# A change to a kernel

A Trainium2 kernel in raw Bass. Each change is traced through the code before it is run; then its result is given, and at the end why.

## The inputs

From the reference program:

~~~python
D_MODEL = 1024
BATCH = 1
SEQ = 512
DEPTH = 2
BLOCK = 128
EPS = 1e-6
HEAD_DIM = 64
SB_HEADS = 8
SW_HEADS = 8
SW_KV_HEADS = 2
SW_GROUP = SW_HEADS // SW_KV_HEADS
WINDOW = 128
SB_WIDTH = SB_HEADS * HEAD_DIM
SW_Q_WIDTH = SW_HEADS * HEAD_DIM
SW_KV_WIDTH = SW_KV_HEADS * HEAD_DIM
EVEN_SPLITS = [SB_WIDTH, SB_WIDTH, SB_WIDTH, SW_Q_WIDTH, SW_KV_WIDTH, SW_KV_WIDTH]
EVEN_IN_WIDTH = sum(EVEN_SPLITS)
EVEN_OUT_WIDTH = SB_WIDTH + SW_Q_WIDTH
REL_BUCKETS = 32
REL_MAX_DIST = 128
MLA_HEADS = 16
MLA_NOPE_DIM = 64
MLA_ROPE_DIM = 32
MLA_V_DIM = 64
MLA_Q_RANK = 384
MLA_KV_RANK = 256
MLA_DOWN_WIDTH = MLA_Q_RANK + MLA_KV_RANK + MLA_ROPE_DIM
ROPE_THETA = 10000.0
FFN_HIDDEN = -(-8 * D_MODEL // (3 * 256)) * 256
N_EVEN = (DEPTH + 1) // 2
N_ODD = DEPTH // 2
F32 = jnp.float32
DEPTH_2 = 1
MIX_DIM = D_MODEL
RWKV_HEADS = 8
RWKV_HEAD_DIM = 64
RWKV_DIM = RWKV_HEADS * RWKV_HEAD_DIM
LORA_W = 64
LORA_A = 64
LORA_G = 128
DIFF_HEADS = 4
DIFF_HEAD_DIM = 64
Q_BLOCK = 128
def setup_inputs(seed=0):
    out = dict(first_inputs(seed))
    for name, value in second_inputs(seed + 1).items():
        if name != "x":
            out[name + "_2"] = value
    return out
def setup_inputs(seed=0):
    import zlib
    import numpy as np
    out = dict(_drawn_inputs(seed))
    spreads = {}
    factors = {'even_sinks': 2.958,
     'mla_q_norm': 8.0,
     'mla_kv_norm': 7.014,
     'k_k_2': 8.0,
     'ln_x_b_2': 5.959,
     'lambda_q1_2': 4.301,
     'lambda_k1_2': 4.157,
     'lambda_q2_2': 5.789,
     'conv_b_2': 3.486}
    for name, (base, spread) in spreads.items():
        noise = np.random.default_rng([zlib.crc32(name.encode()), seed]).standard_normal(out[name].shape)
        drawn = base * np.exp(spread * noise) if base else spread * noise
        out[name] = __import__('jax').numpy.asarray(drawn.astype(out[name].dtype))
    for name, factor in factors.items():
        out[name] = (out[name] * factor).astype(out[name].dtype)
    return out
~~~

## The kernel

This version passes the check below. Parts that the changes do not touch are left out, as marked.

~~~python
from contextlib import ExitStack
import math
import numpy as np
import concourse.bass as bass
from concourse import mybir
F32 = mybir.dt.float32
F32R = mybir.dt.float32r
BF16 = mybir.dt.bfloat16
I32 = mybir.dt.int32
ACT = mybir.ActivationFunctionType
ALU = mybir.AluOpType
AX = mybir.AxisListType
P = 128
SEQ = 512
# ... lines 15 to 24 left out
CH = 64
NCH = SEQ // CH
LAM_INIT = 0.8 - 0.6
BL = 32
UW = 2048
CONST_COLS = {}
# ... lines 31 to 37 left out
        at = sum(c.shape[1] for c in cols)
# ... lines 39 to 126 left out
    first = {}
# ... lines 128 to 137 left out
def build(nc, d, out, scratch, stages):
    units, first = units_of(stages, d)
# ... lines 140 to 142 left out
    for n, (name, tiles) in enumerate(NORMS):
# ... lines 144 to 155 left out
    with ExitStack() as ctx:
        def sb(name, shape, dt=F32):
# ... lines 158 to 164 stand in the diff
        identR = sb("identR", [P, P], F32R)
        identB = sb("identB", [P, P], BF16)
# ... lines 167 to 181 left out
        def C(name):
            at, n = CONST_COLS[name]
            return con[:, at:at + n]
        ident = C("ident")
# ... lines 186 to 274 left out
        at_on = sem("at_on")
# ... lines 276 to 311 left out
        rw_keys = sem("rw_keys")
        rw_zero = sem("rw_zero")
        rw_rk = sem("rw_rk")
# ... lines 315 to 317 left out
        rw_a = sem("rw_a")
# ... lines 319 to 323 left out
        inv_late = sem("inv_late")
        rw_vbd = sem("rw_vbd")
        rw_bq = sem("rw_bq")
        rw_al = sem("rw_al")
        rw_a2 = sem("rw_a2")
        rw_am = sem("rw_am")
        rw_turn = sem("rw_turn")
        rw_tok = sem("rw_tok")
        rw_t = sem("rw_t")
        rw_tl = sem("rw_tl")
        rw_xx = sem("rw_xx")
        rw_xt = sem("rw_xt")
        rw_p = sem("rw_p")
        rw_pc = sem("rw_pc")
        rw_u = sem("rw_u")
        rw_uc = sem("rw_uc")
        rw_s = sem("rw_s")
        rw_st = sem("rw_st")
        rw_y = sem("rw_y")
        rw_yc = sem("rw_yc")
# ... lines 344 to 351 left out
        NS = region(1024, 2, 512)
# ... lines 353 to 380 left out
        SBL = [region(1280) for _ in range(3)] + [otok_e.rearrange("p a b -> p (a b)")[:, 0:1280]]
# ... lines 382 to 384 left out
        QL_AT = [sb_at + 1280 + 512 * t for t in range(3)] + [1280]
        SBL_AT = [sb_at + 3072 + 1280 * i for i in range(3)] + [otok_at]
        def sb_tile(n, lower=False):
            at = (qa_at, ka_at)[n // 4] + 512 * (n % 4)
            if lower:
                at = QL_AT[n] if n < 4 else base0 + 512 * (n - 4)
# ... lines 391 to 427 left out
        kk = region(4 * SEQ, 4, SEQ)
        vv = region(4 * SEQ, 4, SEQ)
        aa = region(4 * SEQ, 4, SEQ)
# ... lines 431 to 439 left out
        KRr, KRk = rr, sgw
        KRrk = arena[:, base1:base1 + 8 * SEQ].rearrange("p (a t s) -> p a t s", a=2, t=4)
# ... lines 442 to 458 left out
        KV = region(512, 2, 4, CH)
        KKtok = region(512, 2, 4, CH)
        Vc = region(4 * CH, 4, CH)
        Toff = region(4 * BL, 4, BL)
        taken[0] = base2 + 4096
        late_xt = region(2048)
        AR = region(1024, 2, 2, 4 * CH)
        S = region(512, 2, 4, CH)
        XTbd = [x.rearrange("p (a b) -> p a b", b=P) for x in (under_split[:, 4096:6144], late_xt)]
        Pn, U = (NS[:, i, 0:4 * CH].rearrange("p (a b) -> p a b", b=CH) for i in range(2))
        taken[0] = base0
        Aq = region(NCH * 4 * BL, NCH * 4, BL)
        bonus_in = region(4 * CH, 4, CH)
        VAtok = region(1024, 2, 2, 4, CH)
# ... lines 473 to 518 left out
        ATT = {}
# ... lines 520 to 522 left out
        ATT["diff"] = dict(groups=causal_groups(), heads=8, dv=128,
                           q=lambda h: qd[0:66, h, :], k=lambda h: kd[0:66, h, :],
                           v=lambda h, j: vd[j][:, 128 * (h // 2):128 * (h // 2) + 128], scale=0.125, mask=True)
        ATT["diff"].update(g0=48, h0=0, list=[(h, i, tiles) for h in range(8)
                                              for i, tiles in enumerate(ATT["diff"]["groups"])])
# ... lines 528 to 622 left out
        SCORE = (0, 1, 2, 7)
# ... lines 624 to 634 left out
        def chunk(n):
            return slice(n * CH, (n + 1) * CH)
        def base_of(h):
# ... lines 638 to 655 stand in the diff
        ABANK = (7, 5, 7, 6)
        PRE = (4, 5, 7, 4, 5, 7, 4, 5)
        TURN_BANK = (0, 1, 0, 1, 6, 7, 0, 1)
        EVEN_OUT = ((0, 7), (2, 2), (1, 7), (3, 2))
# ... lines 660 to 663 left out
        SBOFF = {0: 0, 1: 512, 3: 896, 2: 1024}
        SBANK = {0: (0, 0), 1: (1, 0), 3: (1, 384), 2: (2, 0)}
        SBSET = ((4, 5, 6), (0, 1, 2))
# ... lines 667 to 671 left out
        def _(sp):
            sp.dma_start(con[:, 0:2 * P], d["const_cols"][:, 0:2 * P]).then_inc(setup_loaded, 16)
# ... lines 674 to 762 left out
        def _(pool):
            links = [0]
            def link(ins):
                links[0] += 1
                ins.then_inc(pool_link, 1)
                pool.wait_ge(pool_link, links[0])
# ... lines 769 to 794 left out
            for s in stages:
# ... lines 796 to 802 left out
                if s == "ffn2":
                    sum_squares("post")
                    at = vcol["ln_ffn_post_2"]
# ... lines 806 to 817 left out
                if s == "mix2":
# ... lines 819 to 842 left out
                    for s in range(BL - 1):
# ... lines 844 to 849 left out
                        last = pool.tensor_tensor(to, to, fresh, ALU.subtract)
                        if s < BL - 2:
                            link(last)
                    last.then_inc(inv_solved, 1)
# ... lines 854 to 856 left out
                    g0 = ATT["diff"]["g0"]
# ... lines 858 to 860 left out
                    pool.wait_ge(rw_keys, 4)
# ... lines 862 to 868 stand in the diff
                        pool.wait_ge(rw_bq, c + 1)
                    def value_rows(c):
                        if c >= 1:
                            pool.wait_ge(rw_turn, 2 * c - 1)
                        pool.tensor_copy(Vc, vv[:, :, chunk(c)]).then_inc(rw_vbd, 1)
                        pool.wait_ge(rw_vbd, c + 1)
                    def inner_rows(first, last):
                        for h in range(2):
                            m = pool.tensor_copy(Aq[quarter(2 * h), 4 * first:4 * last, :],
                                                 Ak[quarter(2 * h), 4 * first:4 * last, quarter(1)])
# ... lines 879 to 881 left out
                    value_rows(0)
                    pool.wait_ge(at_t, g0 + 24)
                    bonus(0)
                    inner_rows(0, 1)
                    pool.wait_ge(rw_al, 1)
# ... lines 887 to 894 stand in the diff
            def link(ins):
                links[0] += 1
                ins.then_inc(act_link, 1)
                act.wait_ge(act_link, links[0])
            def exp_and_log():
                act.preload_act_table_set("natural_log_exp_and_others")
            def split(u):
                if u >= NU:
                    return
                act.wait_ge(w_loaded[u % 2], 16 * (u // 2 + 1))
                if u >= 2:
                    act.wait_ge(*read_of[u - 2])
                for to, frm in split_pieces(u, w_raw, w_hi):
                    last = act.activation(to, frm, ACT.Copy)
                last.then_inc(w_hi_ready, 1)
            def square(j, src, scale):
                if j >= 3:
                    act.wait_ge(sq_used, summed(j - 2))
                act.activation(squares[:, j % 3, :], src, ACT.Square, scale=scale).then_inc(sq_ready, 1)
# ... lines 914 to 946 left out
            def attention(name, between=lambda n: None):
                A = ATT[name]
                groups, g0, h0 = A["list"], A["g0"], A["h0"]
# ... lines 950 to 975 left out
            def latent_attention(half):
                A = ATT[f"mla{half}"]
# ... lines 978 to 1261 left out
            def mix2():
# ... lines 1263 to 1265 left out
                rw, diff = tok_units("rwkv_in"), tok_units("diff_in")
# ... lines 1267 to 1275 left out
                for u in rw:
                    if u > rw[1]:
                        split(u + 1)
                    for t in range(2):
                        j = 2 * (u - rw[0]) + t
                        act.wait_ge(lin_free, L + j + 1)
                        act.activation(rwkv_tile(j), shift[:, j % 3, :], ACT.Identity,
                                       scale=mu1[:, j:j + 1]).then_inc(lin_act, 1)
# ... lines 1284 to 1295 left out
                for t in range(4):
# ... lines 1297 to 1308 left out
                    act.activation(RT[:, 0, :], RT[:, 0, :], ACT.Exp, scale=-DS).then_inc(rw_exp, 1)
# ... lines 1310 to 1313 left out
                    act.activation(RT[:, 1, :], RT[:, 1, :], ACT.Exp, scale=-0.5, bias=epsb[:, 2:3]).then_inc(rw_rn, 1)
                act.wait_ge(rw_facl, 1)
                act.activation(fac[:, :, 0:NCH - 1], facl[:, :, 0:NCH - 1], ACT.Exp, scale=-DS)
                act.wait_ge(rw_rk, 4)
                attention("diff")
                def off_diagonal(c):
                    act.wait_ge(rw_t, c + 1)
                    if c >= 1:
# ... lines 1322 to 1344 stand in the diff
                for c in range(NCH):
# ... lines 1346 to 1364 stand in the diff
                    act.activation(NS[:, t % 2, :], vv[:, t, :], ACT.Square).then_inc(gn_sq, 1)
                def group_rstd(t):
# ... lines 1367 to 1369 left out
                    link(act.activation(XiT[:, t % 2, :], bank[VAR[t % 2]][:, :], ACT.Ln, scale=1.0 / 64,
                                        bias=epsb[:, 3:4]))
                    act.activation(XiT[:, t % 2, :], XiT[:, t % 2, :], ACT.Exp, scale=-0.5).then_inc(gn_rstd, 1)
                def group_high(t):
                    act.wait_ge(gn_out, t + 1)
                    act.activation(XH[:, t, :], Xi[:, t % 2, :], ACT.Copy).then_inc(gn_hi, 1)
                act.wait_ge(rw_yc, NCH)
# ... lines 1377 to 1398 left out
        def _(dve):
            links = [0]
            def link(ins):
                links[0] += 1
                ins.then_inc(dve_link, 1)
                dve.wait_ge(dve_link, links[0])
            def split(u):
                if u >= NU:
                    return
                dve.wait_ge(w_hi_ready, units_split(u + 1))
                for (to, frm), (hi, _) in zip(split_pieces(u, w_raw, w_lo), split_pieces(u, w_raw, w_hi)):
                    last = dve.tensor_tensor(to, frm, hi.bitcast(F32), ALU.subtract)
                last.then_inc(w_lo_ready, 1)
# ... lines 1412 to 1419 left out
            def attention(name, between=lambda n: None):
                A = ATT[name]
                groups, g0, h0 = A["list"], A["g0"], A["h0"]
                last_gi = len(A["groups"]) - 1
                def maxima(n):
# ... lines 1425 to 1432 left out
                    for i, k0, nk, c in tiles:
                        last = dve.tensor_reduce(rowmax[:, hh % 2, i:i + 1], src[:, c:c + P * nk], AX.X, ALU.max)
                    link(last)
                    dve.tensor_scalar(negm[:, hh % 2, i0:i1 + 1], rowmax[:, hh % 2, i0:i1 + 1], -A["scale"], None,
                                      ALU.mult).then_inc(at_m, 1)
# ... lines 1438 to 1999 left out
                def inner(t):
                    dve.wait_ge(rw_a, t + 1)
                    dve.tensor_tensor(Ak.rearrange("p (c t) s -> p t c s", t=4)[:, t, :, :],
                                      bank[ABANK[t]][:, :].rearrange("p (c s) -> p c s", s=CH), strict, ALU.mult)\
                       .then_inc(rw_ak, 1)
# ... lines 2005 to 2061 left out
            def decays(t):
                dve.wait_ge(rw_sig, 2 * t + 2)
                if t >= 1:
                    dve.wait_ge(rw_keys, t)
                    dve.wait_ge(rw_rk, t)
# ... lines 2067 to 2075 left out
            def keys_of(t):
                a = aa[:, t, :]
                dve.wait_ge(rw_exp, t + 1)
                dve.wait_ge(rw_rn, t + 1)
                dve.scalar_tensor_tensor(RT[:, 1, :], kk[:, t, :], V("k_k_2", t), RT[:, 1, :], ALU.mult, ALU.mult)\
                   .then_inc(rw_kh, 1)
                dve.wait_ge(rw_kh, t + 1)
                link(dve.tensor_tensor(a, a, RT[:, 1, :], ALU.mult))
# ... lines 2084 to 2113 stand in the diff
                    dve.tensor_tensor(o, o, ssd[:, 4 * h:4 * h + 4].unsqueeze(2).broadcast_to([P, 4, P]),
# ... lines 2115 to 2142 stand in the diff
                    dve.wait_ge(gn_rstd, t + 1)
                    if t >= 2:
                        dve.wait_ge(gn_hi, t - 1)
                    link(dve.scalar_tensor_tensor(y, y, V("ln_x_w_2", t), XiT[:, t % 2, :], ALU.mult, ALU.mult))
                    dve.wait_ge(gn_gate, t + 1)
                    dve.scalar_tensor_tensor(Xi[:, t % 2, :], y, V("ln_x_b_2", t), bank[GATE[t % 2]][:, :],
                                             ALU.add, ALU.mult).then_inc(gn_out, 1)
                def low(t):
                    dve.wait_ge(gn_hi, t + 1)
                    dve.tensor_tensor(XL[:, t, :], Xi[:, t % 2, :], XH[:, t, :].bitcast(F32), ALU.subtract)\
                       .then_inc(gn_lo, 1)
                dve.wait_ge(rw_yc, NCH)
                for t in range(4):
                    finish(t)
                    if t >= 1:
                        low(t - 1)
                low(3)
# ... lines 2160 to 2173 left out
        def _(pe):
# ... lines 2175 to 2239 left out
            def attention(name, between=lambda n: None):
                A = ATT[name]
# ... lines 2242 to 2255 left out
                def turn(n):
                    g = g0 + n
                    h, gi, tiles = groups[n]
                    pe.wait_ge(at_p, g + 1)
                    if g >= 2:
                        pe.wait_ge(at_pt, g - 1)
                    for i, k0, nk, c in tiles:
                        for j in range(nk):
                            s = slice(c + P * j, c + P * (j + 1))
                            m = pe.transpose(bank[3 + g % 2][:, s], Pb[:, g % 3, s], ident)
                    m.then_inc(at_t, 1)
# ... lines 2267 to 2293 left out
            def latent_attention(half, L):
                A = ATT[f"mla{half}"]
# ... lines 2296 to 2307 left out
                def turn(n):
                    h, gi, tiles = groups[n]
                    g = g0 + n
                    pe.wait_ge(at_w, g + 1)
                    if g >= 2:
                        pe.wait_ge(at_pt, g - 1)
                    for i, k0, nk, c in tiles:
                        for j in range(nk):
                            s = slice(c + P * j, c + P * (j + 1))
                            m = pe.transpose(bank[3 + g % 2][:, s], Pm[:, g % 4, s], ident)
                    m.then_inc(at_t, 1)
# ... lines 2319 to 2352 left out
                def turn(n):
                    tiles = banded_keys(n)[2]
                    pe.wait_ge(wn_w, n + 1)
                    if n >= 2:
                        pe.wait_ge(wn_pt, n - 1)
                    for k in range(2):
                        for j in range(tiles):
                            c = 256 - P * tiles + P * j
                            m = pe.transpose(bank[n % 2][:, P * (k * tiles + j):P * (k * tiles + j + 1)],
                                             Pw[:, n % 4, k, c:c + P], ident)
                    m.then_inc(wn_t, 1)
# ... lines 2364 to 2530 left out
                def turn(f):
                    pe.wait_ge(x_loaded[min(f, KT - 2)], 16 if f < KT - 2 else 32)
                    if f >= 4:
                        pe.wait_ge(turned_out, f - 2)
                    for i in range(ST):
                        m = pe.transpose(bank[4 + f % 4][:, P * i:P * (i + 1)], xtok[:, i, P * f:P * (f + 1)], ident)
                    m.then_inc(turned, 1)
# ... lines 2538 to 2547 left out
                        def part(k, t, i):
                            w, x = ((hi, XH), (hi, XL), (lo, XH))[i]
                            return pe.matmul(bank[t][:, :], w[:, k, P * t:P * (t + 1)], x[:, k, :],
                                             start=(k == 0 and i == 0), stop=(k == KT - 1 and i == 2))
# ... lines 2552 to 2799 left out
            def mix2():
                L = lin_base["mix2"]
                pe.wait_ge(down_added, down_base["ffn1"] + 4)
                for u in tok_units("rwkv_in"):
# ... lines 2804 to 2808 left out
                    else:
                        for t in range(2):
# ... lines 2811 to 2813 left out
                            if j == 1 and t == 0:
# ... lines 2815 to 2818 left out
                                pe.matmul(bank[7][:, :], C("ones"), sq_acc2, start=True, stop=True).then_inc(ss_ready, 1)
# ... lines 2820 to 2822 left out
                for u in tok_units("diff_in"):
                    j = u - first["diff_in"]
                    unit(u)
                    for t in range((2, 2, 2, 2, 4, 4)[j]):
# ... lines 2827 to 2833 left out
                        else:
                            token_tile(u, KT, 256, lambda w, k: w[:, k, :], 256, 0, t, L).then_inc(lin_ready, 1)
                            if j == 4:
                                value_mean(t)
# ... lines 2838 to 2845 stand in the diff
                pe.wait_ge(lin_free, L)
                pe.wait_ge(alibi_loaded, 16 * 16)
                attention("diff")
                rwkv_chunks()
                group_norm(L)
                linear("mix_out", L + 2, skip=1)
                pe.wait_ge(rstd_ready, norm_use["post"])
                pe.wait_ge(sq_used, all_summed("post"))
                pe.matmul(bank[7][:, :], C("ones"), sq_acc, start=True, stop=False)
                pe.wait_ge(sq_ready, LAST_POST + 1)
                pe.matmul(bank[7][:, :], C("ones"), squares[:, LAST_POST % 3, :], start=False, stop=True)\
                    .then_inc(ss_ready, 1)
            def value_mean(t):
# ... lines 2859 to 2862 left out
                pe.matmul(bank[CENTRE[t]][:, :], C("half_ones"), vv[:, t, :], start=True, stop=True).then_inc(rw_vm, 1)
# ... lines 2864 to 2873 left out
            def key_sums(t):
                pe.wait_ge(rw_sqs, t + 1)
                pe.wait_ge(rw_sig, 8)
# ... lines 2877 to 2931 stand in the diff
                        pe.wait_ge(inv_back, 128)
                    else:
# ... lines 2934 to 2940 stand in the diff
                    pe.wait_ge(rw_tl, c + 1)
                    if c == 4:
                        pe.wait_ge(inv_late, 64)
# ... lines 2944 to 2950 stand in the diff
                    pe.wait_ge(ot_ready, t + 1)
                    for i in range(ST):
                        m = pe.transpose(bank[t][:, P * i:P * (i + 1)], otok_d[:, i, P * t:P * (t + 1)], ident)
# ... lines 2954 to 3026 stand in the diff
                def gate(t):
                    if t >= 2:
# ... lines 3029 to 3031 left out
                def variance(t):
# ... lines 3033 to 3035 left out
                    pe.matmul(bank[VAR[t % 2]][:, :], C("half_ones"), NS[:, t % 2, :], start=True, stop=True)\
                      .then_inc(gn_var, 1)
                def rows(k, start=False, stop=False):
                    for t in range(2):
                        for j, (w, x) in enumerate(((hi, XH), (hi, XL), (lo, XH))):
                            m = pe.matmul(bank[(L + t) % 4][:, :], w[:, k, P * t:P * (t + 1)], x[:, k, :],
                                          start=(start and j == 0), stop=(stop and j == 2))
# ... lines 3043 to 3050 stand in the diff
                rows(4, start=True)
# ... lines 3052 to 3094 left out
~~~

## The check

Each version is built for the chip and then run in the instruction-level simulator with its race detector on. The run must end, and the outputs must be finite and agree with the reference within bounds. A version can fail by a data race, a semaphore race, a deadlock, NaN or inf, wrong values, a read of memory that it has not written, or a refusal by the build. The simulator fills memory that was never written with NaN and refuses most reads of bytes that still belong to an earlier tile.

## Change 1, to the kernel above

~~~diff
--- before.py
+++ after.py
@@ -158,7 +158,8 @@
             return ctx.enter_context(nc.sbuf_tensor(name, shape, dt))
         def sem(name):
             return ctx.enter_context(nc.semaphore(name))
-        bank = [ctx.enter_context(nc.psum_tensor(f"bank{i}", [P, 512], F32)) for i in range(8)]
+        banks = ctx.enter_context(nc.psum_tensor("banks", [P, 8 * 512], F32))
+        bank = [banks[:, 512 * i:512 * (i + 1)] for i in range(8)]
         nconst = d["const_cols"].shape[1]
         con = sb("con", [P, nconst])
         X = sb("X", [P, KT, SEQ])
@@ -638,18 +639,29 @@
             return 64 * (h % 2)
         def side(h):
             return slice(CH * h, CH * (h + 1))
+        def token_side(t, r):
+            return side((r + t) % 2)
         def quarter(q):
             return slice(BL * q, BL * (q + 1))
         def pairs(x):
             return x.rearrange("p (a b) -> p a b", a=4)
         def compact(b, at=0):
             return pairs(bank[b][:, at:at + 4 * CH])
+        def two_banks(b, at=0):
+            both = banks[:, 512 * b:512 * (b + 2)].rearrange("p (e x) -> p e x", e=2)
+            return both[:, :, at:at + 2 * CH].rearrange("p e (a d) -> p a e d", a=2)
+        def by_pair(x):
+            return x.rearrange("p (a e) d -> p a e d", a=2)
         def feature_blocks(x):
             return x.rearrange("p (a b) -> p a b", b=P)
         def token_major(half, t):
             return X[:, 4 * half:4 * half + 4, P * t:P * (t + 1)]
         def XT(c):
             return XTbd[c // 4][:, 4 * (c % 4):4 * (c % 4) + 4, :]
+        def off_block(c):
+            return bank[0][:, 4 * BL:8 * BL] if c else bank[7][:, 0:4 * BL]
+        def inverse_block(c):
+            return bank[6 if c else 7][:, 0:4 * BL]
         inv = nc.dram_tensor("inverse_blocks", (3, P, BL * BL), F32, kind="Internal").ap()
         VAR, GATE = (4, 5), (6, 7)
         CENTRE = (4, 5, 7, 4)
@@ -862,7 +874,7 @@
                     pool.wait_ge(rw_vc, 4)
                     def bonus(c):
                         if c >= 1:
-                            pool.wait_ge(rw_a2, c)
+                            pool.wait_ge(rw_a2, 2 * c)
                         r_k = V("r_k_2", 0, 4).unsqueeze(2).broadcast_to([P, 4, CH])
                         link(pool.tensor_tensor(bonus_in, KRr[:, :, chunk(c)], kk[:, :, chunk(c)], ALU.mult))
                         pool.tensor_tensor(bonus_in, bonus_in, r_k, ALU.mult).then_inc(rw_bq, 1)
@@ -887,8 +899,8 @@
                     inner_rows(1, NCH)
                     pool.wait_ge(rw_al, 2)
                     for c in range(1, NCH):
+                        value_rows(c)
                         bonus(c)
-                        value_rows(c)
         @block.scalar
         def _(act):
             links = [0]
@@ -1322,23 +1334,24 @@
                         act.wait_ge(rw_xx, c)
                     for h in range(2):
                         r = quarter(2 * h + 1)
-                        m = act.activation(Toff[r, :, :], pairs(bank[7][r, 0:4 * BL]), ACT.Copy, scale=-1.0)
+                        m = act.activation(Toff[r, :, :], pairs(off_block(c)[r, :]), ACT.Copy, scale=-1.0)
                     m.then_inc(rw_tl, 1)
-                def token_major(c):
+                def values_by_token(c):
                     act.wait_ge(rw_turn, 2 * c + 1)
                     if c >= 2:
                         act.wait_ge(rw_y, c - 1)
                     act.activation(VAtok[:, c % 2, :, :, :].rearrange("p a t d -> p (a t d)"), bank[6][:, :],
                                    ACT.Copy).then_inc(rw_tok, 1)
+                def keys_by_token(c):
                     act.wait_ge(rw_turn, 2 * c + 2)
-                    act.activation(KKtok[:, c % 2, :, :], compact(5), ACT.Copy).then_inc(rw_tok, 1)
+                    act.activation(by_pair(KKtok[:, c % 2, :, :]), two_banks(2, 2 * CH), ACT.Copy).then_inc(rw_tok, 1)
                 def diff_out(t):
                     act.wait_ge(ot_turned, turn_base["mix2"] + t + 1)
                     act.activation(XH[:, 4 + t, :], bank[t][:, :], ACT.Copy, scale=subg).then_inc(ot_hi, 1)
                 act.wait_ge(sub_sum, 1)
                 link(act.activation(ssd, ssd, ACT.Ln, scale=1.0 / 128, bias=epsb[:, 1:2]))
                 act.activation(ssd, ssd, ACT.Exp, scale=-0.5).then_inc(sub_rstd, 1)
-                token_major(0)
+                values_by_token(0)
                 diff_out(0)
                 diff_out(1)
                 off_diagonal(0)
@@ -1346,19 +1359,23 @@
                     act.wait_ge(rw_p, c + 1)
                     if c >= 1:
                         act.wait_ge(rw_u, c)
-                    act.activation(Pn, compact(0), ACT.Copy, scale=-1.0).then_inc(rw_pc, 1)
+                    act.activation(by_pair(Pn), two_banks(0), ACT.Copy, scale=-1.0).then_inc(rw_pc, 1)
                     if c == 0:
                         diff_out(2)
                         diff_out(3)
+                    elif c + 1 < NCH:
+                        keys_by_token(c)
                     act.wait_ge(rw_u, c + 1)
                     if c >= 1:
                         act.wait_ge(rw_y, c)
-                    act.activation(U, compact(1), ACT.Copy).then_inc(rw_uc, 1)
+                    act.activation(U, compact(1, 4 * CH), ACT.Copy).then_inc(rw_uc, 1)
+                    if c == 0:
+                        keys_by_token(0)
                     if c == NCH - 1:
                         split(first["mix_out"])
                     if c + 1 < NCH:
                         off_diagonal(c + 1)
-                        token_major(c + 1)
+                        values_by_token(c + 1)
                 def group_square(t):
                     if t >= 2:
                         act.wait_ge(gn_var, t - 1)
@@ -2084,30 +2101,35 @@
                 dve.tensor_tensor(KRk[:, t, :], RT[:, 1, :], RT[:, 0, :], ALU.mult)
                 dve.tensor_tensor(a, a, RT[:, 2, :], ALU.mult).then_inc(rw_keys, 1)
             def rwkv_chunks():
-                def keys(c):
-                    dve.wait_ge(rw_a2, c + 1)
-                    if c >= 2:
-                        dve.wait_ge(rw_y, c - 1)
-                    incl, strict = (C(n).unsqueeze(1).broadcast_to([P, 4, CH]) for n in ("incl", "strict"))
-                    by_key = pairs(bank[5][:, :])
+                incl, strict = (C(n).unsqueeze(1).broadcast_to([P, 4, CH]) for n in ("incl", "strict"))
+                def by_keys(c):
+                    dve.wait_ge(rw_a2, 2 * c + 1)
+                    by_key = pairs(bank[4][:, :])
                     dve.tensor_tensor(KV[:, c % 2, :, :], by_key[:, :, CH:2 * CH], strict, ALU.mult)
-                    dve.tensor_tensor(pairs(AR[:, c % 2, 0, :]), compact(4), incl, ALU.mult)
-                    dve.tensor_tensor(pairs(AR[:, c % 2, 1, :]), by_key[:, :, 0:CH], incl, ALU.mult)
+                    dve.tensor_tensor(pairs(AR[:, c % 2, 1, :]), by_key[:, :, 0:CH], incl, ALU.mult).then_inc(rw_am, 1)
+                def by_rates(c):
+                    dve.wait_ge(rw_a2, 2 * c + 2)
+                    dve.tensor_tensor(pairs(AR[:, c % 2, 0, :]), compact(5), incl, ALU.mult)
                     y = vv[:, :, chunk(c)]
                     dve.wait_ge(rw_vbd, c + 1)
-                    dve.tensor_tensor(y, y, compact(4, 4 * CH), ALU.mult).then_inc(rw_am, 1)
+                    dve.tensor_tensor(y, y, compact(5, 4 * CH), ALU.mult).then_inc(rw_am, 1)
                 def inverse(c):
                     dve.wait_ge(rw_xx, c + 1)
                     for h in range(2):
                         m = dve.tensor_copy(XT(c)[quarter(2 * h), :, quarter(2 * h + 1)],
-                                            pairs(bank[7][quarter(2 * h), 0:4 * BL]))
+                                            pairs(inverse_block(c)[quarter(2 * h), :]))
                     m.then_inc(rw_xt, 1)
                 def diff_low(t):
                     dve.wait_ge(ot_turned, turn_base["mix2"] + 4)
                     dve.wait_ge(ot_hi, ot_base["mix2"] + t + 1)
                     dve.scalar_tensor_tensor(XL[:, 4 + t, :], bank[t][:, :], subg, XH[:, 4 + t, :].bitcast(F32),
                                              ALU.mult, ALU.subtract).then_inc(ot_lo, 1)
-                keys(0)
+                def added(c):
+                    dve.wait_ge(rw_y, c + 1)
+                    y = vv[:, :, chunk(c)]
+                    dve.tensor_tensor(y, y, compact(7), ALU.add).then_inc(rw_yc, 1)
+                by_keys(0)
+                by_rates(0)
                 dve.wait_ge(sub_rstd, 1)
                 for h in range(4):
                     o = otok_d[:, :, 128 * h:128 * h + 128]
@@ -2115,28 +2137,26 @@
                                       ALU.mult).then_inc(ot_ready, 1)
                 diff_low(0)
                 diff_low(1)
+                inverse(0)
+                diff_low(2)
+                diff_low(3)
                 for c in range(NCH):
+                    if c >= 1:
+                        added(c - 1)
                     if c + 1 < NCH:
-                        keys(c + 1)
-                        if c == 0:
-                            inverse(0)
-                            diff_low(2)
-                            diff_low(3)
+                        by_keys(c + 1)
                         new = S[:, (c + 1) % 2, :, :]
                         rate = fac[:, :, c:c + 1].broadcast_to([P, 4, CH])
                         dve.wait_ge(rw_s, c + 1)
                         if c == 0:
-                            dve.tensor_tensor(new, compact(2), rate, ALU.mult).then_inc(rw_st, 1)
+                            dve.tensor_tensor(by_pair(new), two_banks(2), by_pair(rate), ALU.mult).then_inc(rw_st, 1)
                         else:
-                            link(dve.tensor_tensor(new, S[:, c % 2, :, :], compact(2), ALU.add))
+                            link(dve.tensor_tensor(by_pair(new), by_pair(S[:, c % 2, :, :]), two_banks(2), ALU.add))
                             dve.tensor_tensor(new, new, rate, ALU.mult).then_inc(rw_st, 1)
-                    dve.wait_ge(rw_y, c + 1)
-                    y = vv[:, :, chunk(c)]
-                    dve.tensor_tensor(y, y, compact(3), ALU.add).then_inc(rw_yc, 1)
-                    if c == NCH - 1:
-                        split(first["mix_out"])
-                    if c + 1 < NCH:
                         inverse(c + 1)
+                        by_rates(c + 1)
+                added(NCH - 1)
+                split(first["mix_out"])
             def group_norm():
                 def finish(t):
                     y = vv[:, t, :]
@@ -2838,8 +2858,7 @@
                             if j == 5 and t == 0:
                                 pe.wait_ge(rw_vc, 4)
                             if j == 5 and t < 2:
-                                inner(2 * t)
-                                inner(2 * t + 1)
+                                inner(t)
                         L += 1
                     if j == 5:
                         pe.wait_ge(rw_ak, 4)
@@ -2877,55 +2896,92 @@
                 if t >= 1:
                     pe.wait_ge(rw_max, t)
                 pe.matmul(bank[7][:, :], C("half_ones"), RT[:, 1, :], start=True, stop=True).then_inc(rw_sum, 1)
-            def inner(t):
-                if t == 2:
+            def inner(i):
+                if i == 1:
                     pe.wait_ge(rw_ak, 1)
-                pe.wait_ge(rw_keys, t + 1)
+                pe.wait_ge(rw_keys, 2 * i + 2)
                 for c in range(NCH):
-                    for r in (side(0), side(1)):
-                        m = pe.matmul(bank[ABANK[t]][r, chunk(c)], aa[r, t, chunk(c)], KRk[r, t, chunk(c)],
-                                      start=True, stop=True)
-                m.then_inc(rw_a, 1)
+                    for t in (2 * i, 2 * i + 1):
+                        for r in range(2):
+                            m = pe.matmul(bank[ABANK[t]][token_side(t, r), chunk(c)], aa[side(r), t, chunk(c)],
+                                          KRk[side(r), t, chunk(c)], start=True, stop=True)
+                        if c == NCH - 1:
+                            m.then_inc(rw_a, 1)
             def fill(n):
                 for _ in range(n):
                     pe.matmul(bank[1][:, :], ident, con[:, 0:512], start=True, stop=True)
             def rwkv_chunks():
                 def part(t, n=CH):
                     return slice(n * t, n * (t + 1))
-                sides = [side(0), side(1)]
-                def keys(c):
-                    if c == 0:
-                        pe.wait_ge(rw_rk, 4)
-                        pe.wait_ge(rw_keys, 4)
-                    else:
-                        pe.wait_ge(rw_tok, 2 * c)
-                    for t in range(4):
-                        for r in sides:
-                            pe.matmul(bank[4][r, part(t)], aa[r, t, chunk(c)], KRr[r, t, chunk(c)], start=True, stop=True)
-                        for r in sides:
-                            pe.matmul(bank[5][r, part(t, P)].rearrange("p (a b) -> p a b", a=2), kk[r, t, chunk(c)],
-                                      KRrk[r, :, t, chunk(c)], start=True, stop=True)
-                    pe.wait_ge(rw_bq, c + 1)
-                    pe.matmul(bank[4][:, 4 * CH:8 * CH], C("half_ones"), bonus_in, start=True, stop=True).then_inc(rw_a2, 1)
-                def turn(c):
-                    pe.wait_ge(rw_vbd, c + 1)
-                    if c == 0:
-                        pe.wait_ge(at_on, ATT["diff"]["h0"] + 8)
-                    else:
-                        pe.wait_ge(rw_tok, 2 * c - 1)
-                    for t in range(4):
-                        for r in sides:
-                            pe.matmul(bank[6][r, part(t)], Vc[r, t, :], ident[r, r], start=True, stop=True)
-                        for r in sides:
-                            m = pe.matmul(bank[6][r, part(4 + t)], aa[r, t, chunk(c)], ident[r, r], start=True, stop=True)
-                    m.then_inc(rw_turn, 1)
-                    if c == 0:
-                        fill(2)
-                    pe.wait_ge(rw_am, c + 1)
-                    for t in range(4):
-                        for r in sides:
-                            m = pe.matmul(bank[5][r, part(t)], kk[r, t, chunk(c)], ident[r, r], start=True, stop=True)
-                    m.then_inc(rw_turn, 1)
+                def key_rate(c, t):
+                    for r in range(2):
+                        m = pe.matmul(bank[5][token_side(t, r), part(t)], aa[side(r), t, chunk(c)], KRr[side(r), t, chunk(c)],
+                                      start=True, stop=True)
+                    return m
+                def key_key(c, t):
+                    for r in range(2):
+                        m = pe.matmul(bank[4][token_side(t, r), part(t, P)].rearrange("p (a b) -> p a b", a=2),
+                                      kk[side(r), t, chunk(c)], KRrk[side(r), :, t, chunk(c)], start=True, stop=True)
+                    return m
+                def bonus():
+                    return pe.matmul(bank[5][:, 4 * CH:8 * CH], C("half_ones"), bonus_in, start=True, stop=True)
+                def turn_value(t):
+                    for r in range(2):
+                        pe.matmul(bank[6][token_side(t, r), part(t)], Vc[side(r), t, :], ident[side(r), side(r)],
+                                  start=True, stop=True)
+                def turn_rate(c, t):
+                    for r in range(2):
+                        m = pe.matmul(bank[6][token_side(t, r), part(4 + t)], aa[side(r), t, chunk(c)],
+                                      ident[side(r), side(r)], start=True, stop=True)
+                    return m
+                def turn_key(c, t):
+                    for r in range(2):
+                        m = pe.matmul(bank[2 + t % 2][token_side(t, r), part(2 + t // 2)], kk[side(r), t, chunk(c)],
+                                      ident[side(r), side(r)], start=True, stop=True)
+                    return m
+                def from_values(c, t):
+                    for r in range(2):
+                        k = token_side(t, r)
+                        m = pe.matmul(bank[t % 2][k, part(t // 2)], KV[k, c % 2, t, :], VAtok[k, c % 2, 0, t, :],
+                                      start=(t < 2), stop=(c == 0), skip_group_check=True)
+                    return m
+                def from_state(c, t):
+                    for r in range(2):
+                        m = pe.matmul(bank[t % 2][token_side(t, r), part(t // 2)], KRk[side(r), t, chunk(c)], S[side(r), c % 2, t, :],
+                                      start=False, stop=True, skip_group_check=True)
+                    return m
+                def state_solved(c, t, last=False):
+                    for r in range(2):
+                        k = token_side(t, r)
+                        m = pe.matmul(bank[1][k, part(4 + t)], XT(c)[k, t, k], Pn[k, t, :], start=True, stop=True)
+                    if last:
+                        m.then_inc(rw_u, 1)
+                def state_values(c, t):
+                    for r in range(2):
+                        k = token_side(t, r)
+                        pe.matmul(bank[2 + t % 2][side(r), part(t // 2)], KKtok[k, c % 2, t, :], VAtok[k, c % 2, 0, t, :],
+                                  start=(t < 2), stop=False, skip_group_check=True)
+                def state_update(c, t):
+                    for r in range(2):
+                        k = token_side(t, r)
+                        m = pe.matmul(bank[2 + t % 2][side(r), part(t // 2)], VAtok[k, c % 2, 1, t, :], U[k, t, :],
+                                      start=False, stop=True, skip_group_check=True)
+                    return m
+                def out_values(c, t):
+                    for r in range(2):
+                        k = token_side(t, r)
+                        pe.matmul(bank[7][side(r), part(t)], VAtok[k, c % 2, 0, t, :], AR[k, c % 2, 1, part(t)],
+                                  start=(t == 0), stop=False, skip_group_check=True)
+                def out_state(c, t):
+                    for r in range(2):
+                        pe.matmul(bank[7][side(r), part(t)], S[side(r), c % 2, t, :], KRr[side(r), t, chunk(c)],
+                                  start=False, stop=False, skip_group_check=True)
+                def out_update(c, t):
+                    for r in range(2):
+                        k = token_side(t, r)
+                        m = pe.matmul(bank[7][side(r), part(t)], U[k, t, :], AR[k, c % 2, 0, part(t)],
+                                      start=False, stop=True, skip_group_check=True)
+                    return m
                 def off_diagonal(c):
                     pe.wait_ge(rw_al, min(c, 1) + 1)
                     if c == 0:
@@ -2934,7 +2990,7 @@
                         pe.wait_ge(rw_xt, c)
                     for t in range(4):
                         for h in range(2):
-                            m = pe.matmul(bank[7][quarter(2 * h + 1), part(t, BL)], Aq[quarter(2 * h), 4 * c + t, :],
+                            m = pe.matmul(off_block(c)[quarter(2 * h + 1), part(t, BL)], Aq[quarter(2 * h), 4 * c + t, :],
                                           Xc[quarter(2 * h), 4 * c + t, :], start=True, stop=True)
                     m.then_inc(rw_t, 1)
                 def inverse(c):
@@ -2944,7 +3000,7 @@
                     for t in range(4):
                         for h in range(2):
                             r = quarter(2 * h + 1)
-                            m = pe.matmul(bank[7][quarter(2 * h), part(t, BL)], Toff[r, t, :], XT(c)[r, t, r],
+                            m = pe.matmul(inverse_block(c)[quarter(2 * h), part(t, BL)], Toff[r, t, :], XT(c)[r, t, r],
                                           start=True, stop=True)
                     m.then_inc(rw_xx, 1)
                 def diff_out(t):
@@ -2954,73 +3010,128 @@
                     m.then_inc(ot_turned, 1)
                 def diff_kept(t):
                     pe.wait_ge(ot_lo, ot_base["mix2"] + t + 1)
-                keys(0)
-                turn(0)
+                pe.wait_ge(rw_rk, 4)
+                pe.wait_ge(rw_keys, 4)
+                key_key(0, 0)
+                key_key(0, 2)
+                key_rate(0, 0)
+                key_rate(0, 2)
+                pe.wait_ge(rw_bq, 1)
+                bonus()
+                key_key(0, 1)
+                key_key(0, 3).then_inc(rw_a2, 1)
+                key_rate(0, 1)
+                key_rate(0, 3).then_inc(rw_a2, 1)
+                pe.wait_ge(rw_vbd, 1)
+                pe.wait_ge(at_on, ATT["diff"]["h0"] + 8)
+                for t in (0, 2):
+                    turn_value(t)
+                    turn_rate(0, t)
+                fill(1)
+                for t in (1, 3):
+                    turn_value(t)
+                    m = turn_rate(0, t)
+                m.then_inc(rw_turn, 1)
+                fill(1)
                 for t in range(4):
                     diff_out(t)
+                pe.wait_ge(rw_am, 1)
+                key_key(1, 0)
+                key_key(1, 2)
                 off_diagonal(0)
+                pe.wait_ge(rw_tok, 1)
+                diff_kept(1)
+                for t in range(4):
+                    m = from_values(0, t)
+                m.then_inc(rw_p, 1)
+                inverse(0)
                 for c in range(NCH):
-                    e = c % 2
-                    pe.wait_ge(rw_tok, 2 * c + 1)
-                    pe.wait_ge(rw_am, c + 1)
+                    last = c == NCH - 1
                     if c >= 1:
                         pe.wait_ge(rw_st, c)
-                        pe.wait_ge(rw_pc, c)
-                    else:
-                        diff_kept(0)
-                    for t in range(4):
-                        for r in sides:
-                            m = pe.matmul(bank[0][r, part(t)], KV[r, e, t, :], VAtok[r, e, 0, t, :],
-                                          start=True, stop=(c == 0))
+                        for t in range(4):
+                            m = from_state(c, t)
+                        m.then_inc(rw_p, 1)
+                        if not last:
+                            for t in range(4):
+                                m = turn_key(c, t)
+                            m.then_inc(rw_turn, 1)
+                    pe.wait_ge(rw_xt, c + 1)
+                    if not last:
+                        pe.wait_ge(rw_vbd, c + 2)
+                        pe.wait_ge(rw_tok, 2 * c + 1)
+                    for te in (0, 2):
+                        if not last:
+                            turn_value(te)
                         if c >= 1:
-                            for r in sides:
-                                m = pe.matmul(bank[0][r, part(t)], KRk[r, t, chunk(c)], S[r, e, t, :], start=False, stop=True)
-                    m.then_inc(rw_p, 1)
-                    if c + 1 < NCH:
-                        keys(c + 1)
+                            out_values(c - 1, te + 1)
+                        if not last:
+                            turn_rate(c + 1, te)
+                        if c >= 1:
+                            m = out_update(c - 1, te + 1)
+                    if c >= 1:
+                        m.then_inc(rw_y, 1)
                     if c == 0:
-                        inverse(0)
-                        diff_kept(1)
                         fill(1)
                     pe.wait_ge(rw_pc, c + 1)
-                    pe.wait_ge(rw_xt, c + 1)
-                    for t in range(4):
-                        for r in sides:
-                            m = pe.matmul(bank[1][r, part(t)], XT(c)[r, t, r], Pn[r, t, :], start=True, stop=True)
-                    m.then_inc(rw_u, 1)
-                    if c + 1 < NCH:
-                        off_diagonal(c + 1)
-                    pe.wait_ge(rw_tok, 2 * c + 2)
+                    for te in (0, 2):
+                        state_solved(c, te)
+                        if not last:
+                            m = key_key(c + 1, te + 1)
+                        state_solved(c, te + 1, te == 2)
+                    if not last:
+                        m.then_inc(rw_a2, 1)
                     if c == 0:
                         diff_kept(3)
-                    for t in range(4):
-                        for r in sides:
-                            pe.matmul(bank[2][r, part(t)], KKtok[r, e, t, :], VAtok[r, e, 0, t, :],
-                                      start=(t == 0), stop=False, skip_group_check=True)
+                        for t in range(4):
+                            m = turn_key(0, t)
+                        m.then_inc(rw_turn, 1)
+                    if not last:
+                        off_diagonal(c + 1)
+                        pe.wait_ge(rw_tok, 2 * c + 2)
+                        for t in range(4):
+                            state_values(c, t)
                     if c >= 1:
                         pe.wait_ge(rw_yc, c)
-                    for t in range(4):
-                        for r in sides:
-                            pe.matmul(bank[3][r, part(t)], VAtok[r, e, 0, t, :], AR[r, e, 1, part(t)],
-                                      start=(t == 0), stop=False, skip_group_check=True)
+                    for te in (0, 2):
+                        out_values(c, te)
+                        if not last:
+                            turn_value(te + 1)
+                            m = turn_rate(c + 1, te + 1)
                         if c >= 1:
-                            for r in sides:
-                                pe.matmul(bank[3][r, part(t)], S[r, e, t, :], KRr[r, t, chunk(c)],
-                                          start=False, stop=False, skip_group_check=True)
+                            out_state(c, te)
+                            out_state(c, te + 1)
+                    if not last:
+                        m.then_inc(rw_turn, 1)
                     pe.wait_ge(rw_uc, c + 1)
-                    for t in range(4):
-                        for r in sides:
-                            m = pe.matmul(bank[2][r, part(t)], VAtok[r, e, 1, t, :], U[r, t, :],
-                                          start=False, stop=True, skip_group_check=True)
-                    m.then_inc(rw_s, 1)
-                    for t in range(4):
-                        for r in sides:
-                            m = pe.matmul(bank[3][r, part(t)], U[r, t, :], AR[r, e, 0, part(t)],
-                                          start=False, stop=True, skip_group_check=True)
-                    m.then_inc(rw_y, 1)
-                    if c + 1 < NCH:
-                        turn(c + 1)
+                    if not last:
+                        for t in range(4):
+                            m = state_update(c, t)
+                        m.then_inc(rw_s, 1)
+                    pe.wait_ge(rw_am, 2 * c + 2)
+                    for te in (0, 2):
+                        out_update(c, te)
+                        if not last:
+                            key_rate(c + 1, te + 1)
+                    if c + 2 < NCH:
+                        pe.wait_ge(rw_am, 2 * c + 3)
+                        key_key(c + 2, 0)
+                        key_key(c + 2, 2)
+                    if not last:
+                        pe.wait_ge(rw_am, 2 * c + 3)
+                        pe.wait_ge(rw_tok, 2 * c + 3)
                         inverse(c + 1)
+                        for t in range(4):
+                            from_values(c + 1, t)
+                        key_rate(c + 1, 0)
+                        key_rate(c + 1, 2)
+                        pe.wait_ge(rw_bq, c + 2)
+                        bonus().then_inc(rw_a2, 1)
+                fill(1)
+                for t in (1, 3):
+                    out_values(NCH - 1, t)
+                    m = out_update(NCH - 1, t)
+                m.then_inc(rw_y, 1)
             def group_norm(L):
                 u = first["mix_out"]
                 hi, lo = wv(u, 256, KT)
@@ -3043,8 +3154,8 @@
                         if stop:
                             m.then_inc(lin_ready, 1)
                 gate(0)
+                pe.wait_ge(rw_yc, NCH)
                 gate(1)
-                pe.wait_ge(rw_yc, NCH)
                 variance(0)
                 variance(1)
                 unit(u)
~~~

### Trace

1. Inventory, in the diff's order.
 - The eight PSUM tensors become one `banks`, with `bank[i]` as slices.
 - Helpers are added: `token_side`, `two_banks`, `by_pair`, `off_block` (bank 7 cols 0:128 for c=0, else bank 0 cols 128:256), `inverse_block` (bank 7, else bank 6).
 - Pool: `bonus` waits `rw_a2 >= 2*c`, and `value_rows` now precedes `bonus`.
 - Act: `token_major` splits into `values_by_token` and `keys_by_token` (banks 2, 3). Pn is read from banks 0 and 1, and U from bank 1 cols 256:512.
 - DVE: `keys` splits into `by_keys` (bank 4) and `by_rates` (bank 5). S is read from banks 2 and 3, and `added` reads bank 7.
 - PE: `inner` pairs two t. All chunk matmuls are rewritten and reordered, with `fill` calls placed between them.
 - group_norm: `gate(0)` precedes the `rw_yc` wait and `gate(1)` now follows it.

2. Shapes of the new views. `two_banks(0)` is p, a (step 64), e (step 512), d. `by_pair(Pn)` is p, a, e, d with t = 2a+e. PE writes tile t to `bank[t % 2]`, `part(t // 2)`, so e = t%2 and a = t//2 agree. The S update has one PSUM input (banks 2 and 3) beside SBUF, which VectorE permits. All outputs are SBUF fp32. No illegal operand is visible.

3. Do the side swaps stay consistent? For t=1, r=0 the token rows sit on partitions 64:128. `inner`, `key_key`, `key_rate`, `turn_*` and `from_values` all use k = `token_side(t, r)`, and feature-side operands keep `side(r)`. `state_update` contracts over k and writes `side(r)`. The mapping is coherent, assuming the masks are equal on both halves. The lines that build them are left out.

4. Semaphore counts.
 - `rw_a2`: 2 in the prologue, then in trip c 2c+3 at `key_key(c+1, 3)` and 2c+4 at `bonus()`. DVE waits 2(c+1)+1 and 2(c+1)+2, which match. Pool's `bonus(c)` at 2c means the previous bonus matmul finished.
 - `rw_turn`: 1 (values 0), 2 (keys 0), 3 (values 1), then in trip c 2c+2 and 2c+3. Act waits for exactly those.
 - `rw_tok`: values(0)=1, keys(0)=2, values(1)=3, and in trip 3 keys=8, values(4)=9. The PE waits 2c+1, 2c+2 and 2c+3 agree.
 - `rw_am`: by_keys(0)=1, by_rates(0)=2, by_keys(c+1)=2c+3, by_rates(c+1)=2c+4.
 - `rw_p`: 1 from `from_values(0)`, then c+1 from `from_state`.
 - `rw_y`: c in trip c, and 8 at the tail.
 Each wait has its increment.

5. Is there a cycle? In trip c DVE takes `added(c-1)` (rw_y c), by_keys(c+1) (a2 2c+3), rw_s c+1, inverse (rw_xx c+2), then by_rates (a2 2c+4). PE issues them in that same order: rw_y c before state_solved, a2 2c+3, rw_s, rw_xx, a2 2c+4. PE's `rw_yc >= c` follows its own rw_y c. In the last trip, DVE skips to `added(7)`, which the tail releases. No deadlock appears.

6. Accumulation bits. `from_values` with t=0 and t=1 has start set, clearing banks 0 and 1 on both halves; t=2 and 3 then overwrite. Between it and `from_state(c)` come `key_rate` and `bonus` (bank 5) only. The start=True writes of `off_diagonal(c+1)` to bank 0 come before `from_values(c+1)`. Bank 7: `out_values(c, 0)` starts, and `out_state(c, te+1)` writes its columns first with bits clear. The later `out_values(c, te+1)` in the next trip adds. For c≥1 off_block and inverse_block leave bank 7, so no start intervenes.

7. Bank 6 sharing: `turn_value` in trip c follows `rw_tok >= 2*c+1` and `rw_xt >= c+1`, so both readers are done. `inverse(c+1)` follows `rw_tok >= 2*c+3`. Banks 2 and 3: `turn_key(c)` follows `rw_st >= c`, and `state_values` follows `rw_tok >= 2*c+2`. In trip 0, `diff_kept(3)` guards them.

8. Who else writes bank 1, now that it holds half of P? The unchanged `fill` does: `pe.matmul(bank[1][:, :], ident, con[:, 0:512], start=True, stop=True)`. That covers all 512 columns and all partitions. Each call needs checking.
 - The two prologue fills run before `diff_out(1)` and hold no live bank 1 data.
 - The tail fill follows `rw_uc >= 8`, and Pn(7) and U(7) have both been read.
 - Trip 0's fill is the suspicious one. PE order is: `from_values(0, t)` for t=0..3, with t=1 and t=3 into bank 1 cols 0:64 and 64:128; `rw_p` becomes 1; `inverse(0)`; wait `rw_xt >= 1`; wait `rw_vbd >= 2` and `rw_tok >= 1`; turns for te=0 and 2; `if c == 0: fill(1)`; only then `pe.wait_ge(rw_pc, c + 1)`.

9. Could an earlier wait already order Act's read before that fill? Act does values_by_token(0), diff_out(0), diff_out(1), off_diagonal(0) (rw_tl 1), waits `rw_p >= 1`, then `act.activation(by_pair(Pn), two_banks(0), ...)` with rw_pc. `rw_xt` 1 comes from DVE after `rw_xx` 1, which depends on Act at the latest through `rw_tl` 1, before the Pn read. `rw_tok` 1 is earlier still. `rw_vbd` 2 is Pool's and depends on `rw_turn` 1. None of the three implies rw_pc 1. The Pn read of bank 1 and the fill's write of bank 1 are unordered, on the same bytes. In the old code P was only in bank 0, read through `compact(0)`, so this fill did not touch it.

10. Consequence: the PSUM page of the Trainium skill states that a TensorE write and a ScalarE read of one bank and quadrant at once is a collision, and that colliding reads return wrong data. If the fill lands first, Pn for t=1 and 3 becomes constants from `con`, finite but wrong. If it lands later, the values survive, yet nothing orders the pair.

11. Remaining places. `gate(0)` writes bank 6 after rw_xt 8, when the last reader is done. `inner(1)` rewrites bank 7 after `rw_ak >= 1`. `fill` in trip 0 also has no other reader to upset: U(0) is written to bank 1 after it. diff_low(1)'s read of bank 1 is closed by `diff_kept(1)`.

12. Weighing: counts, bits and shapes hold. One fault stands, the trip 0 `fill(1)` into bank 1 ahead of the `rw_pc` wait while Act reads P for the odd tiles there. It exists on every schedule as a missing order, so the race detector should report it before any comparison of values. The forecast is a data race; wrong values would be the second choice.

Verdict before the run: it fails with a data race (chance of passing: 5 in 100).

### Result

The version failed with a data race.

~~~text
PsumBankConflict: PSUM bank conflict (core 0): PE WRITE(banks) and the earlier PE WRITE(banks) both use PSUM bank 4, partitions 64-95, and nothing orders them: the earlier instruction is PE instruction #6460 and engine PE is only synchronized with PE instructions through #6450. PSUM collision: two Tensor Engine matmuls from different row tiles (stationary operands at SBUF partitions 64 and 0, tiling mode 64x64) write the same PSUM bank quadrant (partitions 64-127 and 64-127) without ordering. The PE array runs different row tiles of one tiling mode concurrently; on trn2 this is NRT error 1004 (PSUM_COLLISION) at 4 or more fp32 columns per matmul and silently wrong sums at 1-2 columns.
Prior Instruction I-10513 :  PE Matmult out=[dt.float32@banks_set+264448:[[4096, 64], [1, 128]]] in=[dt.float32@arena_set+1660928:[[25856, 64], [2048, 2], [1, 64]], dt.float32@arena_set+1665024:[[25856, 64], [1, 64]]] start_tensor_calc=True stop_tensor_calc=True tile_size=(64, 64) tile_position=(64, 64) 
Current Instruction I-10520 :  PE Matmult out=[dt.float32@banks_set+264320:[[4096, 64], [1, 128]]] in=[dt.float32@arena_set+5632:[[25856, 64], [2048, 2], [1, 64]], dt.float32@arena_set+9728:[[25856, 64], [1, 64]]] start_tensor_calc=True stop_tensor_calc=True tile_size=(64, 64) tile_position=(0, 64) 
~~~

## Trying a fix

The message names `key_key`: bank 4 starts at element 2048, so offsets 264448 and 264320 are tiles 2 and 1 at partition 64. The earlier matmul has its stationary operand at partition 64, the later at 0, because `token_side` swaps sides for odd t. They are the prologue's `key_key(0, 2)` and `key_key(0, 1)`. `bonus()` stands between them, but no wait there covers #6460. The odd-tile swap set this off. PE must observe its own completion at each such switch. `key_rate` in bank 5, the prologue turns in bank 6 and the tail `out_update` to `out_values` in bank 7 lack it too, as does `key_rate(c + 1, 3)` to `key_rate(c + 1, 0)`. Elsewhere a returned count covers the switch. Separately, step 8's `fill(1)` races the `Pn` read; bank 7 is free there after `rw_xt`.

~~~diff
--- before.py
+++ after.py
@@ -343,4 +343,5 @@
         rw_y = sem("rw_y")
         rw_yc = sem("rw_yc")
+        pe_rows = sem("pe_rows")
         gn_sq = sem("gn_sq")
         gn_var = sem("gn_var")
@@ -2908,7 +2909,7 @@
                         if c == NCH - 1:
                             m.then_inc(rw_a, 1)
-            def fill(n):
+            def fill(n, b=1):
                 for _ in range(n):
-                    pe.matmul(bank[1][:, :], ident, con[:, 0:512], start=True, stop=True)
+                    pe.matmul(bank[b][:, :], ident, con[:, 0:512], start=True, stop=True)
             def rwkv_chunks():
                 def part(t, n=CH):
@@ -3016,7 +3017,8 @@
                 key_key(0, 2)
                 key_rate(0, 0)
-                key_rate(0, 2)
+                key_rate(0, 2).then_inc(pe_rows, 1)
                 pe.wait_ge(rw_bq, 1)
                 bonus()
+                pe.wait_ge(pe_rows, 1)
                 key_key(0, 1)
                 key_key(0, 3).then_inc(rw_a2, 1)
@@ -3027,6 +3029,8 @@
                 for t in (0, 2):
                     turn_value(t)
-                    turn_rate(0, t)
+                    m = turn_rate(0, t)
+                m.then_inc(pe_rows, 1)
                 fill(1)
+                pe.wait_ge(pe_rows, 2)
                 for t in (1, 3):
                     turn_value(t)
@@ -3073,5 +3077,5 @@
                         m.then_inc(rw_y, 1)
                     if c == 0:
-                        fill(1)
+                        fill(1, 7)
                     pe.wait_ge(rw_pc, c + 1)
                     for te in (0, 2):
@@ -3111,7 +3115,8 @@
                     pe.wait_ge(rw_am, 2 * c + 2)
                     for te in (0, 2):
-                        out_update(c, te)
+                        m = out_update(c, te)
                         if not last:
-                            key_rate(c + 1, te + 1)
+                            m = key_rate(c + 1, te + 1)
+                    m.then_inc(pe_rows, 1)
                     if c + 2 < NCH:
                         pe.wait_ge(rw_am, 2 * c + 3)
@@ -3124,4 +3129,5 @@
                         for t in range(4):
                             from_values(c + 1, t)
+                        pe.wait_ge(pe_rows, c + 3)
                         key_rate(c + 1, 0)
                         key_rate(c + 1, 2)
@@ -3129,4 +3135,5 @@
                         bonus().then_inc(rw_a2, 1)
                 fill(1)
+                pe.wait_ge(pe_rows, NCH + 2)
                 for t in (1, 3):
                     out_values(NCH - 1, t)
~~~

`pe_rows` reaches 1 and 2 in the prologue, `c + 3` in trip c and 10 after trip 7. Every wait follows its increment on PE, so no cycle arises. Each uncovered switch of row tiles is then ordered, and the trip 0 fill leaves bank 1 alone. The risks are one more semaphore, a detector that wants more than a self-wait, the early `gate(0)`, and masks on left-out lines. Passing looks more likely than not. Chance of passing: 77 in 100.

The patched version failed with a data race.

~~~text
PsumBankConflict: PSUM bank conflict (core 0): PE WRITE(banks) and the earlier PE WRITE(banks) both use PSUM bank 1, partitions 64-95, and nothing orders them: the earlier instruction is PE instruction #6627 and engine PE is only synchronized with PE instructions through #6608. PSUM collision: two Tensor Engine matmuls from different row tiles (stationary operands at SBUF partitions 64 and 0, tiling mode 64x64) write the same PSUM bank quadrant (partitions 64-127 and 64-127) without ordering. The PE array runs different row tiles of one tiling mode concurrently; on trn2 this is NRT error 1004 (PSUM_COLLISION) at 4 or more fp32 columns per matmul and silently wrong sums at 1-2 columns. Order the two with a semaphore wait, or put them on different banks. (neuron-cc's scheduler fences such pairs, in a pass concourse does not run; Tile serializes the accesses to each PSUM bank.)
[cut]
~~~

### A second try, on top of the first

The bank 4 fault is gone; one it hid now shows, which the first sweep for such switches missed. The message ends in a cut. In bank 1 `from_values` takes both its stationary `KV[k]` and its output from `k`, so for t = 1 and 3 partition 64 feeds partition 64. `from_state` reads `KRk[side(r)]` and writes `token_side(t, r)`, so partition 0 feeds 64. Trip c ends with `from_values(c + 1, t)`; trip c + 1 opens with `from_state` behind `rw_st`, whose chain counts only the earlier `state_update`. The last self-wait covers `key_rate(c + 1, 3)`, also earlier. The change's odd-tile swap set it off. PE must observe `from_values(c + 1, 3)`; one wait after it also covers the `key_rate` switch. `state_solved` follows `rw_pc`, so that switch holds.

~~~diff
--- before.py
+++ after.py
@@ -3128,6 +3128,7 @@
                         inverse(c + 1)
                         for t in range(4):
-                            from_values(c + 1, t)
-                        pe.wait_ge(pe_rows, c + 3)
+                            m = from_values(c + 1, t)
+                        m.then_inc(pe_rows, 1)
+                        pe.wait_ge(pe_rows, 2 * c + 4)
                         key_rate(c + 1, 0)
                         key_rate(c + 1, 2)
@@ -3135,5 +3136,5 @@
                         bonus().then_inc(rw_a2, 1)
                 fill(1)
-                pe.wait_ge(pe_rows, NCH + 2)
+                pe.wait_ge(pe_rows, 2 * NCH + 1)
                 for t in (1, 3):
                     out_values(NCH - 1, t)
~~~

`pe_rows` is 2 after the prologue, then rises to 2c + 3 at the output updates and 2c + 4 at `from_values`. Trip 7 adds only the first, giving 17, which the tail wait asks for. No wait precedes its increment. Self-waits demonstrably satisfied the detector in bank 4. The other switches, recounted with each stationary slice, are covered. What remains is a fault in later trips, in `gate(0)` or in the masks. Chance of passing: 83 in 100.

The patched version passed the check.

The run confirms that the detector accepts the self-waits and that the masks and `gate(0)` hold; the patched version was not run on a chip. The patch cures the fault. It orders more than the fault needs: `key_rate(c + 1, 0)` now waits for all of `from_values(c + 1, t)`, where a wait before `from_state` would serve bank 1. The tail and `key_rate` waits were not tested alone. False in the first try: "Elsewhere a returned count covers the switch"; `from_values` to `from_state` was uncovered. For the same reason its "Each uncovered switch of row tiles is then ordered" is false. In the second try, "Trip c ends with `from_values(c + 1, t)`" is loose: `key_rate(c + 1, 0)`, `key_rate(c + 1, 2)` and `bonus()` follow it, but they write bank 5 only.

## Why change 1 failed

The rule comes from the message and from the Trainium skill's PSUM page: matmuls of one tiling mode from different row tiles may run concurrently, and software must order them when they write one bank quadrant. Before the change one `r` chose both operand and output rows, so in tiling mode 64x64 each quadrant of these banks had a single row tile. The same rule decides the second fault, inside one accumulation. That page measured error 1004 at 4 or more columns; these write 128 and 64, so the same error is possible on a chip if the two overlap.

The trace in hindsight. The forecast of a data race was right. The cause was not: steps 8 to 10 rest on `fill(1)` against the Act read of P, while the message names two PE writes in bank 4. The race in those steps does follow from the printed code, but it comes later in PE order and no run reported it. The patched version lacks it, since it has `fill(1, 7)`.

Step 12 is false in "One fault stands": the bank 4 pair stands earlier, and `from_values` against `from_state` in bank 1 is a further one. Step 3 found the flip to partitions 64:128 but checked only which data meets which, not which row tile writes which quadrant. It also rested on left-out mask lines. Step 6 followed the accumulation bits from `from_values` to `from_state` without comparing their stationary rows. The passing run settles the masks and the counts of steps 4 and 5 only for the repaired order.

To carry over. When a change crosses operand rows and output rows in tiled matmuls, list for each PSUM bank and quadrant which row tiles write it, reading the stationary slice of each matmul. Between writes of one tiling mode from different row tiles to one quadrant of a bank, look for a wait or an explicit drain that covers the completion of the earlier write, whether PE waits on its own count or on one returned by another engine, since the PE's issue order does not keep them apart.
